# A change to a kernel

A Trainium2 kernel in raw Bass. Each change is traced through the code before it is run; then its result is given, and at the end why.

## The inputs

From the reference program:

~~~python
D_MODEL = 1024
BATCH = 1
SEQ = 256
DEPTH = 1
HEAD_DIM = 64
BLOCK_Q = 128
N_SB_HEADS = 4
DIL_PATTERNS = ((128, 1), (512, 4), (2048, 16))
N_DIL_GROUPS = len(DIL_PATTERNS)
N_DIL_HEADS = 4
N_FOX_HEADS = 4
N_DIFF_HEADS = 4
DIFF_QK_DIM = HEAD_DIM // 2
N_BRANCH = 4
BRANCH_WIDTH = 4 * HEAD_DIM
D_FF = 4 * D_MODEL
RMS_EPS = 1e-6
N_ALIBI = N_DIL_GROUPS * N_DIL_HEADS + N_DIFF_HEADS
SB_W = N_SB_HEADS * HEAD_DIM
DIL_W = N_DIL_GROUPS * N_DIL_HEADS * HEAD_DIM
FOX_W = N_FOX_HEADS * HEAD_DIM
DIFF_QK_W = N_DIFF_HEADS * 2 * DIFF_QK_DIM
DIFF_V_W = N_DIFF_HEADS * HEAD_DIM
GATE_W = N_BRANCH * D_MODEL
SPLIT_SIZES = (SB_W,) * 3 + (DIL_W,) * 3 + (FOX_W,) * 3 + (N_FOX_HEADS,) + (DIFF_QK_W, DIFF_QK_W, DIFF_V_W) + (GATE_W,)
D_IN = sum(SPLIT_SIZES)
SPLIT_OFFSETS = tuple(sum(SPLIT_SIZES[:i + 1]) for i in range(len(SPLIT_SIZES) - 1))
DEPTH_2 = 2
N_A_LAYERS = DEPTH_2 // 2
N_B_LAYERS = DEPTH_2 - N_A_LAYERS
RET_HEADS = 4
RET_CHUNK = 128
NSA_HEADS = 16
def setup_inputs(seed=0):
    out = dict(first_inputs(seed))
    for name, value in second_inputs(seed + 1).items():
        if name != "x":
            out[name + "_2"] = value
    return out
def setup_inputs(seed=0):
    import zlib
    import numpy as np
    out = dict(_drawn_inputs(seed))
    spreads = {}
    factors = {'lambda_q2': 3.128, 'lambda_k2': 2.994}
    for name, (base, spread) in spreads.items():
        noise = np.random.default_rng([zlib.crc32(name.encode()), seed]).standard_normal(out[name].shape)
        drawn = base * np.exp(spread * noise) if base else spread * noise
        out[name] = __import__('jax').numpy.asarray(drawn.astype(out[name].dtype))
    for name, factor in factors.items():
        out[name] = (out[name] * factor).astype(out[name].dtype)
    return out
~~~

## The kernel

This version passes the check below. Parts that the changes do not touch are left out, as marked.

~~~python
from contextlib import ExitStack
import numpy as np
import concourse.bass as bass
from concourse import mybir
F32 = mybir.dt.float32
F32R = mybir.dt.float32r
ALU = mybir.AluOpType
ACT = mybir.ActivationFunctionType
AX_X = mybir.AxisListType.X
P = 128
SEQ = 256
D = 1024
KT = D // P
TT = SEQ // P
HD = 64
# ... lines 16 to 21 left out
N_CMP, CMP_LEN, CMP_STRIDE, CMP_HIDDEN = 15, 32, 16, 256
# ... lines 23 to 31 left out
START = {}
# ... lines 33 to 39 left out
GROUP = {}
# ... lines 41 to 47 left out
        self.const, self.step, self.it = const, step, it
# ... lines 49 to 65 left out
        at = At(at)
    if at.const > 0 or at.step > 0:
        engine.wait_ge(semaphore, at.value)
def build(nc, io):
    with ExitStack() as ctx:
        def sb(name, shape, dt=F32, where=None):
            return (where or ctx).enter_context(nc.sbuf_tensor(name, shape, dt))
        def sem(name):
            return ctx.enter_context(nc.semaphore(name))
        raw = sb("raw", [P, SLOTS, CHUNK])
        wh = sb("wh", [P, SLOTS, CHUNK], F32R)
        wl = sb("wl", [P, SLOTS, CHUNK], F32R)
        x = sb("x", [P, TT, D])
        hh = sb("hh", [P, KT, SEQ], F32R)
        hl = sb("hl", [P, KT, SEQ], F32R)
        ident = sb("ident", [P, P])
        gains = sb("gains", [P, len(NORMS) + 1, KT])
        sums = sb("sums", [P, 2 * TT])
        means = sb("means", [P, TT])
        rstd = sb("rstd", [P, TT])
# ... lines 86 to 92 stand in the diff
        w2v = sb("w2v", [P, 2, HD])
        b_f = sb("b_f", [4, 1])
        lams = sb("lams", [P, 4, 32])
        lam = sb("lam", [P, 8])
        lamp = sb("lamp", [P, 2, 32])
        diff_g = sb("diff_g", [P, HD])
        negmax = sb("negmax", [P, 8, 8])
        rowsum = sb("rowsum", [P, 8, 8])
        coef = sb("coef", [P, 8, 8])
        small = sb("small", [P, 8, 8])
        def arena(*tensors):
            with ExitStack() as scope:
                return [sb(n, s, dt, scope) for n, s, dt in tensors]
        xn, = arena(("xn", [P, TT, D], F32))
        def arena_after(used, *tensors):
            with ExitStack() as scope:
                sb(f"skip_{tensors[0][0]}", [P, used // 4], F32, scope)
# ... lines 110 to 118 stand in the diff
        ysh1, ysl1 = arena_after(after_gate, ("ysh1", [P, KT, SEQ], F32R), ("ysl1", [P, KT, SEQ], F32R))
        hid1h, hid1l, r1, grow1 = arena(("hid1h", [P, 32, SEQ], F32R), ("hid1l", [P, 32, SEQ], F32R),
                                        ("r1", [P, 2, 2, 2, SEQ], F32), ("grow1", [P, D], F32))
# ... lines 122 to 130 left out
        (ksw, vsw, nbias, cbias, ys2, relb, hot, stripsb, kct, vct, peb, hidc, pe_in, gate_n, o_n, gate_f) = arena(
            ("ksw", [HD, 2, GROUPS, SEQ], F32), ("vsw", [P, 2, TT, CW], F32), ("nbias", [P, 16, SEQ], F32),
            ("cbias", [P, TT, 16, N_CMP], F32), ("ys2", [P, TT, D], F32), ("relb", [33, 16], F32),
            ("hot", [33, 384], F32), ("stripsb", [16, 384], F32), ("kct", [HD, 60], F32),
            ("vct", [N_CMP, GROUPS, HD], F32), ("peb", [P, 2, 2], F32), ("hidc", [P, 2, 2, 60], F32),
# ... lines 136 to 138 left out
        nq, ns, npt = arena_after(after_nsa, ("nq", [HD, 4, 4, SEQ], F32), ("ns", [P, 2, 6 * CW], F32),
                                  ("npt", [P, 3, 512], F32))
        kvh, kvl, rgh, rgl = arena_after(after_nsa, ("kvh", [P, KT, SEQ], F32R), ("kvl", [P, KT, SEQ], F32R),
                                         ("rgh", [P, 2, 16, 62], F32R), ("rgl", [P, 2, 16, 62], F32R))
        t2, w_gate, cmp_s = arena_after(30 * 1024, ("t2", [P, GROUPS, SEQ], F32), ("w_gate", [P, KT, 48], F32),
                                        ("cmp_s", [62, 2, CW], F32))
        wgh, wgl = arena_after(12 * 1024, ("wgh", [P, KT, 48], F32R), ("wgl", [P, KT, 48], F32R))
        ysh2, ysl2, mixed1, growb = arena_after(after_nsa, ("ysh2", [P, KT, SEQ], F32R), ("ysl2", [P, KT, SEQ], F32R),
                                                ("mixed1", [P, TT, D], F32), ("growb", [P, D], F32))
        acc = [ctx.enter_context(nc.psum_tensor(f"acc{i}", [P, 512], F32)) for i in range(2)]
        aux = ctx.enter_context(nc.psum_tensor("aux", [P, 6, 512], F32))
        full = [sem(f"full{i}") for i in range(SLOTS)]
        hi_ready, lo_ready = sem("hi_ready"), sem("lo_ready")
        mm_done = sem("mm_done")
        acc_out = [sem("acc_out0"), sem("acc_out1")]
# ... lines 154 to 160 stand in the diff
        bias_in = [sem("bias_in0"), sem("bias_in1")]
        v_ready = sem("v_ready")
        scores_done, scores_out = sem("scores_done"), sem("scores_out")
        probs_max, probs_ready = sem("probs_max"), sem("probs_ready")
        probs_turned, pt_ready, pv_done, o_out = sem("probs_turned"), sem("pt_ready"), sem("pv_done"), sem("o_out")
# ... lines 166 to 171 stand in the diff
        relu_out, sq_ready, hid_hi, hid_lo = sem("relu_out"), sem("sq_ready"), sem("hid_hi"), sem("hid_lo")
        rot_out = sem("rot_out")
        ret_const = sem("ret_const")
# ... lines 175 to 230 left out
        def mm(*args, start=False, stop=False):
            return nc.tensor.matmul(*args, start=start, stop=stop)
        def product_t(pe, c, g, ah, al, ready=None):
            c, g = (c if isinstance(c, At) else At(c)), (g if isinstance(g, At) else At(g))
            take(pe, c)
            bank, s = claim(pe, g), c.mod(SLOTS)
            for sub in range(2):
                out = bank[:, sub * SEQ:(sub + 1) * SEQ]
                for k in range(KT):
                    if ready and sub == 0:
                        pe.wait_ge(*ready(k))
                    cols = slice(k * CW + sub * P, k * CW + (sub + 1) * P)
                    mm(out, wh[:, s, cols], ah[:, k, :], start=(k == 0))
                    mm(out, wh[:, s, cols], al[:, k, :])
                    last = mm(out, wl[:, s, cols], ah[:, k, :], stop=(k == KT - 1))
            last.then_inc(mm_done, 1)
        def product_n(pe, c, g, ah, al, k0=0, nk=KT, total=KT, ready=None):
# ... lines 248 to 252 left out
            for t in range(TT):
                out = bank[:, t * CW:(t + 1) * CW]
                tok = slice(t * P, (t + 1) * P)
                for kk in range(nk):
# ... lines 257 to 264 left out
                    last = nc.tensor.matmul(out, al[:, k, tok], wh[:, s, cols], start=False,
                                            stop=(k == total - 1), skip_group_check=True)
            last.then_inc(mm_done, 1)
        def norm_act_squares(act, n, x_waits):
            for t in range(TT):
                for s, v in x_waits(t):
                    act.wait_ge(s, v)
                nc.scalar.activation(xn[:, t, :], x[:, t, :], ACT.Square,
                                     accum_out=sums[:, t:t + 1]).then_inc(squares, 1)
        def norm_pool(pool, n):
            for t in range(TT):
                pool.wait_ge(squares, TT * n + t + 1)
                nc.gpsimd.tensor_scalar(means[:, t:t + 1], sums[:, t:t + 1], 1.0 / D, EPS, ALU.mult, ALU.add
                                        ).then_inc(rstd_step, 1)
                rstd_steps[0] += 1
# ... lines 280 to 296 stand in the diff
            for k in range(KT):
                if k % 2 == 0:
# ... lines 299 to 301 left out
        def norm_dve_lo(dve, count, slot, dst, hi):
            for k in range(KT):
                if k % 2 == 0:
                    dve.wait_ge(norm_hi, KT * count + k + 2)
                nc.vector.scalar_tensor_tensor(dst[:, k, :], aux[:, k // 2, (k % 2) * SEQ:(k % 2 + 1) * SEQ],
                                               gains[:, slot, k:k + 1], hi[:, k, :].bitcast(F32),
                                               ALU.mult, ALU.subtract).then_inc(norm_lo, 1)
# ... lines 309 to 311 left out
        batches1 = ["sb", "d0", "d1", "d2", "fox", "diff0", "diff1"]
        block = ctx.enter_context(nc.Block())
        @block.sync
        def _(sp):
            for t in range(TT):
                sp.dma_start(x[:, t, :], io["x"][t * P:(t + 1) * P]).then_inc(x_in[t], 16)
            sp.dma_start(ident[:], io["ident"]).then_inc(const_in, 16)
            sp.dma_start(gains[:], io["gains"]).then_inc(const_in, 16)
            for s in range(SLOTS):
                sp.dma_start(raw[:, s, :], io["stream"][s]).then_inc(full[s], 16)
                if s == 0:
# ... lines 323 to 329 stand in the diff
                    c = At(s, SLOTS, it)
                    wait(sp, lo_ready, c - (SLOTS - 1))
                    sp.dma_start(raw[:, s, :], io["stream"][bass.ds(c.value, 1)].rearrange("a p n -> p (a n)")
                                 ).then_inc(full[s], 16)
            sp.wait_ge(post_done, 4 * TT)
            sp.dma_start(io["out"].rearrange("(t p) d -> p t d", p=P), x[:]).then_inc(y_out, 16)
            sp.wait_ge(y_out, 16)
        @block.gpsimd
        def _(pool):
            g = nc.gpsimd
            def load(dst, src, s):
                pool.dma_start(dst, src).then_inc(s, 16)
            g.memset(mhalf[:], -0.5).then_inc(setup, 1)
            g.memset(small[:, 6, 0:1], 0.0).then_inc(hid_lo, 1)
            g.memset(small[:, 6, 1:2], 0.0).then_inc(hid_lo, 1)
            pool.wait_ge(setup, 1)
            g.memset(psums[:, :, 4:5], EPS).then_inc(setup, 1)
# ... lines 347 to 352 stand in the diff
            pool.wait_ge(ro_sq, 1)
            g.tensor_scalar(small[:, 0, :], small[:, 1, :], 1.0 / HD, EPS, ALU.mult, ALU.add).then_inc(rstd_step, 1)
            rstd_steps[0] += 1
            pool.wait_ge(rstd_step, rstd_steps[0])
# ... lines 357 to 380 left out
            for h in range(RET_HEADS):
# ... lines 382 to 390 left out
                g.tensor_scalar(small[:, 3, 0:2], small[:, 4, 0:2], 1.0 / RET_DV, EPS, ALU.mult, ALU.add
                                ).then_inc(rstd_step, 1)
                rstd_steps[0] += 1
                pool.wait_ge(rstd_step, rstd_steps[0])
                g.tensor_tensor(small[:, 5, 0:2], small[:, 3, 0:2], mhalf[:, 0:2], ALU.pow).then_inc(ro_r, 1)
            def post(n):
                pool.wait_ge(post_step, n + 1)
                g.tensor_tensor(rstd[:], psum1[:], mhalf[:, 0:TT], ALU.pow).then_inc(post_r, 1)
# ... lines 399 to 422 left out
            for t, n in ((0, first_late), (1, N_CMP)):
                key = CMP_LEN - 1 + P * (1 - t)
                ins = g.tensor_copy(cbias[:, t, :, 0:n], nbias[:, :, key:key + CMP_STRIDE * (n - 1) + 1:CMP_STRIDE])
            ins.then_inc(cb_out, 1)
# ... lines 427 to 435 left out
        def _(act):
# ... lines 437 to 440 left out
            norm_act_hi(act, 0, 0, 0, hh)
            for c in range(1, AHEAD):
                split_hi(act, c)
            def forget_act():
# ... lines 445 to 447 left out
                a.activation(fz[:, 1], fz[:, 0], ACT.Abs).then_inc(f_e, 1)
                act.wait_ge(f_e, 1)
                a.activation(fz[:, 1], fz[:, 1], ACT.Exp, scale=-1.0).then_inc(f_e, 1)
                act.wait_ge(f_e, 2)
                a.activation(fz[:, 1], fz[:, 1], ACT.Ln, bias=1.0).then_inc(f_e, 1)
            def q_out(p):
                g = GROUP["qkv"] + 3 * p
                act.wait_ge(mm_done, 3 * p + 1)
                wait(act, scores_done, p - 1)
                bank = acc[g % 2]
# ... lines 458 to 464 stand in the diff
                else:
                    act.wait_ge(scores_done, 5)
                    for head in range(4):
                        for comp in range(2):
                            ins = a.activation(q_b[0:32, (p + comp) % 2, head, :],
                                               bank[32 * head:32 * head + 32, comp * SEQ:(comp + 1) * SEQ],
                                               ACT.Copy, scale=32 ** -0.5)
                    ins.then_inc(acc_out[g % 2], 1)
# ... lines 473 to 478 left out
            def exps(b):
# ... lines 480 to 489 left out
                for t in range(TT):
                    for h in range(4):
                        w = P * (t + 1)
                        lo = h * P if t == 0 else 512 + h * SEQ
                        ins = a.activation(s_b1[:, lo:lo + w], s_b1[:, lo:lo + w], ACT.Exp,
                                           bias=negmax[:, b, 4 * t + h:4 * t + h + 1],
                                           accum_out=rowsum[:, b, 4 * t + h:4 * t + h + 1])
                ins.then_inc(probs_ready, 1)
            def pt_out(b):
                for j in range(3):
                    act.wait_ge(probs_turned, 3 * b + j + 1)
                    a.activation(pt_b1[:, j, :], aux[:, (3, 4, 0)[j], :], ACT.Copy).then_inc(pt_ready, 1)
            for p in range(6):
# ... lines 503 to 514 left out
                if p == 1:
                    pt_out(0)
# ... lines 517 to 529 left out
            pt_out(5)
            split_hi(act, c + 4)
            gate_out(At(c + 1))
# ... lines 533 to 541 stand in the diff
                    split_hi(act, cc + 3)
                    gate_out(cc)
            for k in range(KT):
# ... lines 545 to 549 left out
            for j in range(4):
                act.wait_ge(mix_ready, j + 1)
                a.activation(hh[:, 2 * j:2 * j + 2, :], gate[:, 2 * j:2 * j + 2, :], ACT.Copy).then_inc(norm_hi, 1)
# ... lines 553 to 589 left out
            for h in range(RET_HEADS):
                c0, g0 = START["ret"] + 6 * h, GROUP["ret"] + 6 * h
                for i in range(6):
# ... lines 593 to 596 left out
                    if i in (2, 3):
                        act.wait_ge(mm_done, c0 + i + 1)
# ... lines 599 to 601 left out
                    if i in (4, 5):
                        act.wait_ge(mm_done, c0 + i + 1)
# ... lines 604 to 613 left out
            def post(n, name, per, junk):
                c0, g0 = START[name], GROUP[name]
                for cb in range(4):
                    for i in range(per):
                        split_hi(act, c0 + per * cb + i + 3)
                    act.wait_ge(mm_done, c0 + per * (cb + 1))
# ... lines 620 to 666 left out
            def n_exps(b):
# ... lines 668 to 671 left out
                for t in range(TT):
                    for h in range(4):
                        w = P * (t + 1)
                        lo = h * P if t == 0 else 512 + h * SEQ
                        ins = a.activation(ns[:, b % 2, lo:lo + w], ns[:, b % 2, lo:lo + w], ACT.Exp,
                                           bias=negmax[:, b % 4, 4 * t + h:4 * t + h + 1],
                                           accum_out=rowsum[:, b % 4, 4 * t + h:4 * t + h + 1])
                ins.then_inc(n_exp, 1)
# ... lines 680 to 684 left out
            def nq_out(i):
# ... lines 686 to 688 left out
                for half in range(2):
                    ins = a.activation(nq[:, i].rearrange("p (s h) (t n) -> p s h t n", h=2, t=2)[:, :, half],
# ... lines 691 to 693 left out
                ins.then_inc(acc_out[g % 2], 1)
# ... lines 695 to 722 left out
            norm(6, 0, 5, hh, lambda t: [(post_done, 2 * TT + t + 1)])
# ... lines 724 to 726 left out
        def _(dve):
            v = nc.vector
            steps = [0]
            def chain(ins):
                steps[0] += 1
# ... lines 732 to 743 stand in the diff
            dve.wait_ge(wf_ready, 1)
            v.tensor_tensor(wfl[:], w_f[:], wfh[:].bitcast(F32), ALU.subtract).then_inc(wf_ready, 1)
            def forget_z():
# ... lines 747 to 752 stand in the diff
                v.tensor_scalar(cum[:, 0], cum[:, 1], -1.0, None, ALU.mult).then_inc(cum_out, 1)
                dve.wait_ge(act_step, 1)
                chain(v.tensor_tensor(lam[:, 4:5], lam[:, 2:3], lam[:, 3:4], ALU.subtract))
                chain(v.tensor_scalar(lam[:, 5:6], lam[:, 4:5], LAMBDA_INIT, -1.0, ALU.add, ALU.mult))
            def k_out(p):
                g = GROUP["qkv"] + 3 * p + 1
                dve.wait_ge(mm_done, 3 * p + 2)
                wait(dve, scores_done, p - 1)
# ... lines 761 to 767 stand in the diff
                    dve.wait_ge(scores_done, 5)
                    for head in range(4):
                        for comp in range(2):
                            ins = v.tensor_copy(k_b[0:32, (p + comp) % 2, head, :],
                                                bank[32 * head:32 * head + 32, comp * SEQ:(comp + 1) * SEQ])
                    ins.then_inc(acc_out[g % 2], 1)
            def heads(ap):
                return ap.rearrange("p (h n) -> p h n", h=4)
            def softmax_in(b):
# ... lines 777 to 781 left out
                ins = v.tensor_tensor(s_b1[:, 512:1536].rearrange("p (h n) -> p h n", h=4),
                                      aux[:, 1:3, :].rearrange("p a (h n) -> p (a h) n", h=2), bias, ALU.add)
                ins.then_inc(scores_out, 1)
                dve.wait_ge(scores_out, b + 1)
                if b == 0:
# ... lines 787 to 789 left out
                    for tt in range(TT):
                        for h in range(4):
# ... lines 792 to 794 left out
                            ins = v.tensor_tensor_scan(seg, seg, seg, 0.0, ALU.add, ALU.max)
# ... lines 796 to 808 left out
            def attn_out(b):
# ... lines 810 to 814 left out
                elif b == 4:
                    chain(v.reciprocal(coef[:, 4, :], rowsum[:, 4, :]))
                    v.tensor_tensor(cols(ys1, 2), o_bank(), per_row(coef[:, 4, :]), ALU.mult).then_inc(o_out, 1)
                elif b == 5:
                    chain(v.reciprocal(coef[:, 5, :], rowsum[:, 5, :]))
                    v.tensor_tensor(og_of(0), o_bank(), per_row(coef[:, 5, :]), ALU.mult).then_inc(o_out, 1)
                else:
                    chain(v.reciprocal(coef[:, 6, :], rowsum[:, 6, :]))
                    chain(v.tensor_scalar(coef[:, 7, :], coef[:, 6, :], lam[:, 5:6], None, ALU.mult))
                    v.tensor_tensor(og_of(1), o_bank(), per_row(coef[:, 7, :]), ALU.mult).then_inc(o_out, 1)
            def dilated():
# ... lines 826 to 829 left out
                for i in range(3):
                    ins = v.tensor_tensor(small[:, 2 + i, :], m, negmax[:, 1 + i, :], ALU.subtract)
                ins.then_inc(sb_c, 1)
                dve.wait_ge(act_step, 2)
                for i in range(3):
                    ins = v.tensor_tensor(small[:, 5 + i, :], small[:, 2 + i, :], rowsum[:, 1 + i, :], ALU.mult)
# ... lines 836 to 839 left out
                for i in range(3):
                    ins = v.tensor_tensor(coef[:, i, :], small[:, 2 + i, :], small[:, 6, :], ALU.mult)
                chain(ins)
                for i in range(3):
                    ins = v.tensor_tensor(og_of(i), og_of(i), per_row(coef[:, i, :]), ALU.mult)
# ... lines 845 to 847 left out
            def differential():
# ... lines 849 to 856 left out
                v.tensor_tensor(cols(ys1, 3), og_of(1), per_row(small[:, 3, :]), ALU.mult).then_inc(ys_ready, 1)
# ... lines 858 to 888 left out
            def mix_lo(j):
                dve.wait_ge(norm_hi, KT + j + 1)
                v.tensor_tensor(hl[:, 2 * j:2 * j + 2, :], gate[:, 2 * j:2 * j + 2, :],
                                hh[:, 2 * j:2 * j + 2, :].bitcast(F32), ALU.subtract).then_inc(norm_lo, 1)
            for n in range(4):
                for j in range(4):
# ... lines 895 to 905 left out
                    v.tensor_tensor(gg, gg, branch_bank(m), ALU.mult).then_inc(branch_out, 1)
# ... lines 907 to 915 left out
            def add_to_x(name, per):
                c0, g0 = START[name], GROUP[name]
                for cb in range(4):
                    for i in range(per):
                        split_lo(dve, c0 + per * cb + i + 3)
                    g = g0 + cb
                    dve.wait_ge(mm_done, c0 + per * (cb + 1))
# ... lines 923 to 925 left out
            def lo_part(slot, dst, hi, before):
                for k in range(KT):
                    if k % 2 == 0:
                        dve.wait_ge(norm_hi, before + k + 2)
                    v.scalar_tensor_tensor(dst[:, k, :], aux[:, k // 2, (k % 2) * SEQ:(k % 2 + 1) * SEQ],
# ... lines 931 to 937 stand in the diff
                    c = At(START["up"] + s, 4, it)
                    n = At(s, 4, it)
# ... lines 940 to 944 left out
                    v.tensor_tensor(r1[:, s % 2, 1], rr, rr, ALU.mult).then_inc(sq_ready, 1)
            add_to_x("down", 4)
            dve.wait_ge(rstd_ready, 3 * TT)
            dve.wait_ge(grow_in[0], 16)
# ... lines 949 to 955 stand in the diff
                for kk in range(4):
                    if kk % 2 == 0:
# ... lines 958 to 960 left out
            for h in range(RET_HEADS):
                c0, g0 = START["ret"] + 6 * h, GROUP["ret"] + 6 * h
                for i in range(6):
                    split_lo(dve, c0 + i + 3)
                    g = g0 + i
                    if i < 2:
                        dve.wait_ge(mm_done, c0 + i + 1)
                        wait(dve, rot_out, 2 * h + i)
                        both = acc[g % 2][:].rearrange("p (a n) -> p a n", a=2)
                        v.tensor_tensor(ra[:, 0], both, cs[:, 0:1, :].broadcast_to([P, 2, SEQ]), ALU.mult)
                        v.tensor_tensor(ra[:, 1], both, cs[:, 1:2, :].broadcast_to([P, 2, SEQ]), ALU.mult
# ... lines 972 to 974 left out
                    if i == 2:
# ... lines 976 to 978 left out
                        v.tensor_tensor(rst[:, SEQ:384], aux[:, 0, SEQ:384], decay[:, h, 0:P], ALU.mult).then_inc(st_out, 1)
                for t in range(TT):
# ... lines 981 to 985 left out
                    v.scalar_tensor_tensor(ry[:, t, :], aux[:, 3 + t, :], small[:, 5, t:t + 1], rg[:, t, :],
                                           ALU.mult, ALU.mult).then_inc(ro_y, 1)
            yt_lo_out(RET_HEADS - 1)
            def post(n, name, per, mixed, grow):
                c0, g0 = START[name], GROUP[name]
# ... lines 991 to 1008 left out
            def ffn_dve(layer):
# ... lines 1010 to 1012 left out
                def one(c, g, n, m, s):
# ... lines 1014 to 1016 left out
                    v.tensor_tensor(ft[:, s % 2, :], fsil[:, s % 2, :], acc[g.mod(2)][:, SEQ:2 * SEQ], ALU.mult
# ... lines 1018 to 1021 left out
                            s)
                for s in range(20, 22):
# ... lines 1024 to 1034 stand in the diff
            def t2_take(i):
                g = g0 + i
                dve.wait_ge(mm_done, kv + i + 1)
# ... lines 1038 to 1040 left out
                for half in range(2):
                    for sh in range(2):
                        ins = v.tensor_copy(
                            t2[HD * sh:HD * sh + HD].rearrange("p (s h) n -> p s h n", h=2)[:, :, half, 0:SEQ - sh],
                            bank[HD * half:HD * half + HD, :].rearrange("p (s n) -> p s n", s=2)[:, :, sh:SEQ])
                ins.then_inc(acc_out[g % 2], 1)
                dve.wait_ge(acc_out[g % 2], g // 2 + 1)
                src = t2[:].rearrange("p g (n r) -> p r g n", r=CMP_STRIDE)
                for half in range(2):
                    s_ap = src[:, 0:CMP_STRIDE:2, :, half:half + N_CMP]
# ... lines 1051 to 1059 left out
            def plain_k(i, dst):
                g = g0 + i
                dve.wait_ge(mm_done, kv + i + 1)
                for half in range(2):
                    ins = v.tensor_copy(dst.rearrange("p (s h) n -> p s h n", h=2)[:, :, half, :],
                                        acc[g % 2][HD * half:HD * half + HD, :].rearrange("p (s n) -> p s n", s=2))
                ins.then_inc(acc_out[g % 2], 1)
# ... lines 1067 to 1125 left out
            def n_out(b):
# ... lines 1127 to 1136 left out
                if kind == 0:
                    v.tensor_tensor(dst, o_bank(), per_row(cc), ALU.mult).then_inc(n_o, 1)
                else:
                    tmp = o_n[:].rearrange("p t (h d) -> p t h d", h=4)
                    v.tensor_tensor(tmp, o_bank(), per_row(cc), ALU.mult).then_inc(n_o, 1)
                    dve.wait_ge(n_o, b + 1)
                    ins = v.tensor_tensor(dst, dst, tmp, ALU.add)
                    if b == 11:
                        ins.then_inc(nys_ready, 1)
# ... lines 1146 to 1173 left out
            for k in range(KT):
                if k % 2 == 0:
                    dve.wait_ge(nys_hi, k + 2)
# ... lines 1177 to 1191 stand in the diff
                for k in range(KT):
                    mm(out, h[:, k, :], hh[:, k, :], start=(k == 0))
                    mm(out, h[:, k, :], hl[:, k, :])
                    last = mm(out, l[:, k, :], hh[:, k, :], stop=(k == KT - 1))
                return last
            def scores(b):
                p = min(b, 5)
                group_out(pe, GROUP["qkv"] + 3 * p)
                group_out(pe, GROUP["qkv"] + 3 * p + 1)
                wait(pe, scores_out, b)
# ... lines 1202 to 1220 stand in the diff
                for j in range(3):
                    for h in range(4):
                        src = s[:, h * P:(h + 1) * P] if j == 0 else s[:, 512 + h * SEQ + (j - 1) * P:512 + h * SEQ + j * P]
                        tr = nc.tensor.transpose(aux[:, (3, 4, 0)[j], h * P:(h + 1) * P], src, ident[:])
                    tr.then_inc(turned_sem, 1)
            def turn(b):
                turn_probs(s_b1, probs_ready, b + 1, probs_turned)
            def pv(b):
# ... lines 1229 to 1231 left out
                for h in range(4):
                    vh = lambda kt: v_b[:, p % 2, kt, h * HD:(h + 1) * HD]
                    if h == 0:
                        pe.wait_ge(pt_ready, 3 * b + 3)
                    mm(aux[:, 5, h * HD:(h + 1) * HD], pt_b1[:, 0, h * P:(h + 1) * P], vh(0), start=True, stop=True)
                    out = aux[:, 5, 256 + h * HD:256 + (h + 1) * HD]
                    mm(out, pt_b1[:, 1, h * P:(h + 1) * P], vh(0), start=True)
                    last = mm(out, pt_b1[:, 2, h * P:(h + 1) * P], vh(1), stop=True)
                last.then_inc(pv_done, 1)
            for p in range(6):
# ... lines 1242 to 1245 left out
                product_t(pe, 3 * p + 1, GROUP["qkv"] + 3 * p + 1, hh, hl)
                if p > 1:
                    turn(p - 1)
                product_n(pe, 3 * p + 2, GROUP["qkv"] + 3 * p + 2, hh, hl)
# ... lines 1250 to 1255 left out
            product_t(pe, c, g, hh, hl)
            turn(5)
            product_t(pe, c + 1, g + 1, hh, hl)
# ... lines 1259 to 1266 stand in the diff
                    product_t(pe, At(c + 4 + s, 4, it), At(g + 4 + s, 4, it), hh, hl)
            def turn_ys(ys, sem_, ready):
                pe.wait_ge(ready, 1)
                for k in range(KT):
                    for t in range(TT):
                        c0 = (k % 2) * SEQ + t * P
                        tr = nc.tensor.transpose(aux[:, k // 2, c0:c0 + P], ys[:, t, k * P:(k + 1) * P], ident[:])
                    if k % 2:
                        tr.then_inc(sem_, 1)
            turn_ys(ys1, ys_turned, ys_ready)
            for n in range(4):
# ... lines 1278 to 1280 left out
                for j in range(4):
# ... lines 1282 to 1287 left out
                    for sub in range(2):
                        out = bank[:, sub * SEQ:(sub + 1) * SEQ]
                        for k in range(2):
# ... lines 1291 to 1295 left out
                            last = mm(out, wl[:, s, w], ysh1[:, 2 * n + k, :], stop=(k == 1))
                    last.then_inc(branch_done if j < 3 else mm_done, 1)
# ... lines 1298 to 1313 left out
            def turn_head(h):
                pe.wait_ge(ro_y, 2 * h + 2)
                wait(pe, yt_lo, 4 * h)
                for kk in range(4):
                    for t in range(TT):
                        cc = (kk % 2) * SEQ + t * P
                        tr = nc.tensor.transpose(aux[:, 1 + kk // 2, cc:cc + P], ry[:, t, kk * P:(kk + 1) * P], ident[:])
                    if kk % 2:
                        tr.then_inc(ry_turned, 1)
            for h in range(RET_HEADS):
                c0, g0 = START["ret"] + 6 * h, GROUP["ret"] + 6 * h
# ... lines 1325 to 1333 left out
                for half in range(2):
                    last = mm(aux[:, 0, SEQ:384], rk[:, half, P:SEQ], rq[:, half, P:SEQ], start=(half == 0), stop=(half == 1))
                last.then_inc(st_done, 1)
# ... lines 1337 to 1342 left out
                mm(aux[:, 3, :], rst[:, 0:P], rv[:, 0, :], start=True, stop=True).then_inc(ro_done, 1)
                mm(aux[:, 4, :], rst[:, P:SEQ], rv[:, 0, :], start=True)
                mm(aux[:, 4, :], rst[:, SEQ:384], rv[:, 1, :], stop=True).then_inc(ro_done, 1)
# ... lines 1346 to 1372 left out
            mm(aux[0:16, 4, 0:384], relb[:], hot[:], start=True, stop=True).then_inc(strip_mm, 1)
# ... lines 1374 to 1379 left out
            for i in range(2):
                pe.wait_ge(gath, 4 * (i + 1))
                for ch in range(2):
# ... lines 1383 to 1392 left out
                    last.then_inc(mm_done, 1)
            def turn_cmp(j):
# ... lines 1395 to 1398 left out
                tr.then_inc(cmp_turned, 1)
# ... lines 1400 to 1407 left out
            for g in range(GROUPS):
                for sub in range(2):
                    last = mm(aux[0:N_CMP, 5, g * HD:(g + 1) * HD], hidc[:, 1, sub, g * N_CMP:(g + 1) * N_CMP],
                              w2v[:, sub, :], start=(sub == 0), stop=(sub == 1))
            last.then_inc(cmp_kv, 1)
            for t in range(TT):
                tr = nc.tensor.transpose(aux[:, 3, t * 48:(t + 1) * 48], gate_f[:, t * P:(t + 1) * P], ident[0:48, 0:48])
            tr.then_inc(ng_mm, 1)
            def n_scores_of(b):
# ... lines 1417 to 1420 left out
                for h in range(4):
                    for t in range(TT):
                        toks = slice(t * P, (t + 1) * P)
# ... lines 1424 to 1429 left out
                        last = mm(out, nq[:, g, h, toks], rhs, start=True, stop=True)
                last.then_inc(n_scores, 1)
            def n_turn_of(b):
                pe.wait_ge(n_exp, b + 1)
                s = ns[:, b % 2]
                for j in n_turn_order(b):
                    for h in range(4):
                        if b % 3 == 2:
                            lo = (j * 4 + h) * N_CMP
                            tr = nc.tensor.transpose(aux[0:N_CMP, 3 + j, h * P:(h + 1) * P], s[:, lo:lo + N_CMP], ident[:])
                        else:
                            lo = h * P if j == 0 else 512 + h * SEQ + (j - 1) * P
                            tr = nc.tensor.transpose(n_turn_bank(b, j)[:, h * P:(h + 1) * P], s[:, lo:lo + P], ident[:])
                    tr.then_inc(n_turn, 1)
            def n_pv_of(b):
# ... lines 1445 to 1447 left out
                for h in range(4):
                    o0, o1 = aux[:, 5, h * HD:(h + 1) * HD], aux[:, 5, 256 + h * HD:256 + (h + 1) * HD]
                    if kind == 2:
                        mm(o0, npt[0:N_CMP, 0, h * P:(h + 1) * P], vct[:, g, :], start=True, stop=True)
                        last = mm(o1, npt[0:N_CMP, 1, h * P:(h + 1) * P], vct[:, g, :], start=True, stop=True)
                    else:
# ... lines 1454 to 1456 left out
                        last = mm(o1, npt[:, 2, h * P:(h + 1) * P], vv(1), stop=True)
                last.then_inc(n_pv, 1)
# ... lines 1459 to 1491 left out
def shape_constants():
# ... lines 1493 to 1503 left out
    tok = np.arange(SEQ)
    theta = (1.0 / (f(10000.0) ** np.linspace(0.0, 1.0, P, dtype=f))).astype(f)
    ang = tok.astype(f)[None, :] * theta[:, None]
    rel = tok[None, :] - np.arange(P)[:, None]
    log_gamma = np.log(1.0 - 2.0 ** (-5.0 - np.arange(RET_HEADS)))
    decay = np.stack([np.where(rel >= 0, np.exp(np.maximum(rel, 0) * g), 0.0) / 16.0 for g in log_gamma], axis=1)
    def one_hot(d):
        hot = np.zeros((33,) + d.shape, f)
        for b in range(32):
            hot[b] = (t5_bucket(d) == b) & (d >= 0)
        hot[32] = d < 0
# ... lines 1515 to 1521 stand in the diff
    }
def k_tiles(w, c0, k0=0, nk=KT, cols=CW):
    part = w[k0 * P:(k0 + nk) * P, c0:c0 + cols].reshape(nk, P, cols).transpose(1, 0, 2).reshape(P, nk * cols)
    if part.shape[1] == CHUNK:
        return part
    return np.concatenate([part, np.zeros((P, CHUNK - part.shape[1]), part.dtype)], axis=1)
def lay_out(a):
    w = a["w_in"][0]
    off = np.cumsum([0, 256, 256, 256, 768, 768, 768, 256, 256, 256, 4, 256, 256, 256, 4096])
    qa, ka, va, qb, kb, vb, qc, kc, vc, ff, qd, kd, vd, gates = off[:14]
    def by_component(c0):
        m = w[:, c0:c0 + CW].reshape(D, 4, 2, 32).transpose(0, 2, 1, 3).reshape(D, CW)
# ... lines 1534 to 1546 left out
        for c0 in (CW * h, D + CW * h):
# ... lines 1548 to 1570 left out
        return np.stack([m, m], axis=2)
# ... lines 1572 to 1588 left out
def program(nc, arrays):
    io = {n: nc.dram_tensor(f"in_{n}", v.shape, F32, kind="ExternalInput").ap() for n, v in arrays.items()}
    io["strip"] = nc.dram_tensor("strip", (16, 384), F32, kind="Internal").ap()
    io["out"] = nc.dram_tensor("y", (SEQ, D), F32, kind="ExternalOutput").ap()
# ... lines 1593 to 1603 left out
~~~

## The check

Each version is built for the chip and then run in the instruction-level simulator with its race detector on. The run must end, and the outputs must be finite and agree with the reference within bounds. A version can fail by a data race, a semaphore race, a deadlock, NaN or inf, wrong values, a read of memory that it has not written, or a refusal by the build. The simulator fills memory that was never written with NaN and refuses most reads of bytes that still belong to an earlier tile.

## Change 1, to the kernel above

~~~diff
--- before.py
+++ after.py
@@ -86,7 +86,6 @@
         mhalf = sb("mhalf", [P, 8])
         psums = sb("psums", [P, TT, 5])
         psum1 = sb("psum1", [P, TT])
-        scale_d = sb("scale_d", [P, TT, P])
         w_f = sb("w_f", [P, KT, 4])
         wfh, wfl = sb("wfh", [P, KT, 4], F32R), sb("wfl", [P, KT, 4], F32R)
         w2k = sb("w2k", [P, 2, HD])
@@ -110,9 +109,8 @@
                 return [sb(n, s, dt, scope) for n, s, dt in tensors]
         gate, = arena(("gate", [P, 32, SEQ], F32))
         after_xn, upper, after_gate = 8 * 1024, 16 * 1024, 32 * 1024
-        fz, cum, pick = arena_after(after_xn, ("fz", [4, 2, SEQ], F32), ("cum", [4, 2, SEQ], F32),
-                                    ("pick", [4, 4, SEQ], F32))
-        q_b, k_b = arena_after(upper, ("q_b", [HD, 2, 4, SEQ], F32), ("k_b", [HD, 2, 4, SEQ], F32))
+        fz, cum = arena_after(after_xn, ("fz", [4, 2, SEQ], F32), ("cum", [4, 2, SEQ], F32))
+        q_b, k_b = arena_after(upper, ("q_b", [HD + 2, 2, 4, SEQ], F32), ("k_b", [HD + 2, 2, 4, SEQ], F32))
         (v_b, s_b1, pt_b1, bias_b, ys1, og) = arena_after(
             after_gate, ("v_b", [P, 2, TT, CW], F32), ("s_b1", [P, 6 * CW], F32), ("pt_b1", [P, 3, 512], F32),
             ("bias_b", [P, 2, 4, SEQ], F32), ("ys1", [P, TT, D], F32), ("og", [P, 3, TT, CW], F32))
@@ -154,7 +152,7 @@
         const_in, table_in = sem("const_in"), sem("table_in")
         x_in = [sem("x_in0"), sem("x_in1")]
         setup = sem("setup")
-        squares, rstd_step, rstd_ready, diag_ready = sem("squares"), sem("rstd_step"), sem("rstd_ready"), sem("diag_ready")
+        squares, rstd_step, rstd_ready, xn_ready = sem("squares"), sem("rstd_step"), sem("rstd_ready"), sem("xn_ready")
         turned, norm_hi, norm_lo = sem("turned"), sem("norm_hi"), sem("norm_lo")
         dve_step = sem("dve_step")
         act_step = sem("act_step")
@@ -166,6 +164,7 @@
         sb_l, sb_c, sb_e = sem("sb_l"), sem("sb_c"), sem("sb_e")
         wf_ready, f_done, f_in, f_e, cum_out = (sem("wf_ready"), sem("f_done"), sem("f_in"), sem("f_e"),
                                                 sem("cum_out"))
+        cum_in = sem("cum_in")
         ys_ready, ys_turned, ys_hi, ys_lo = sem("ys_ready"), sem("ys_turned"), sem("ys_hi"), sem("ys_lo")
         branch_done, branch_out = sem("branch_done"), sem("branch_out")
         mix_sum, mix_ready = sem("mix_sum"), sem("mix_ready")
@@ -280,17 +279,17 @@
                 pool.wait_ge(rstd_step, rstd_steps[0])
                 nc.gpsimd.tensor_tensor(rstd[:, t:t + 1], means[:, t:t + 1], mhalf[:, 0:1], ALU.pow
                                         ).then_inc(rstd_ready, 1)
-        def norm_dve_diagonals(dve, n):
+        def norm_dve_scale(dve, n):
             for t in range(TT):
                 dve.wait_ge(rstd_ready, TT * n + t + 1)
-                nc.vector.tensor_scalar(scale_d[:, t, :], ident[:], rstd[:, t:t + 1], None,
-                                        ALU.mult).then_inc(diag_ready, 1)
+                nc.vector.tensor_scalar(xn[:, t, :], x[:, t, :], rstd[:, t:t + 1], None,
+                                        ALU.mult).then_inc(xn_ready, 1)
         def norm_pe(pe, m):
             for t in range(TT):
-                pe.wait_ge(diag_ready, TT * m + t + 1)
+                pe.wait_ge(xn_ready, TT * m + t + 1)
                 for k in range(KT):
                     c0 = (k % 2) * SEQ + t * P
-                    tr = mm(aux[:, k // 2, c0:c0 + P], x[:, t, k * P:(k + 1) * P], scale_d[:, t, :], start=True, stop=True)
+                    tr = nc.tensor.transpose(aux[:, k // 2, c0:c0 + P], xn[:, t, k * P:(k + 1) * P], ident[:])
                     if t == TT - 1 and k % 2:
                         tr.then_inc(turned, 1)
         def norm_act_hi(act, n, count, slot, dst):
@@ -323,7 +322,7 @@
                     for dst, src in ((w_f[:], io["w_f"]), (b_f[:], io["b_forget"].rearrange("(n a) -> n a", a=1)),
                                      (lams[:], io["lams"].rearrange("(a m) n -> a m n", a=1).broadcast_to([P, 4, 32])),
                                      (diff_g[:], io["diff_g"].rearrange("(a n) -> a n", a=1).broadcast_to([P, HD])),
-                                     (pick[:], io["pick"]), (w2k[:], io["w2k"]), (w2v[:], io["w2v"])):
+                                     (w2k[:], io["w2k"]), (w2v[:], io["w2v"])):
                         sp.dma_start(dst, src).then_inc(table_in, 16)
             with sp.Fori(1, N_CHUNKS // SLOTS) as it:
                 for s in range(SLOTS):
@@ -347,6 +346,9 @@
             norm_pool(pool, 0)
             load(bias_b[:, 0], io["bias1"][0], bias_in[0])
             load(bias_b[:, 1], io["bias1"][1], bias_in[1])
+            pool.wait_ge(cum_out, 1)
+            load(q_b[HD:HD + 1, 0, :, :], cum[:, 0, :], cum_in)
+            load(k_b[HD + 1:HD + 2, 0, :, :], cum[:, 1, :], cum_in)
             for b in range(2, 7):
                 pool.wait_ge(scores_out, b - 1)
                 load(bias_b[:, b % 2], io["bias1"][b], bias_in[b % 2])
@@ -458,7 +460,7 @@
                 if p < 5:
                     for half in range(2):
                         ins = a.activation(
-                            q_b[:, p % 2].rearrange("p (s h) n -> p s h n", h=2)[:, :, half, :],
+                            q_b[0:HD, p % 2].rearrange("p (s h) n -> p s h n", h=2)[:, :, half, :],
                             bank[HD * half:HD * half + HD, :].rearrange("p (s n) -> p s n", s=2),
                             ACT.Copy, scale=HD ** -0.5)
                     ins.then_inc(acc_out[g % 2], 1)
@@ -533,9 +535,9 @@
             split_hi(act, c + 5)
             exps(6)
             gate_out(At(c + 2))
-            pt_out(6)
             split_hi(act, c + 6)
             gate_out(At(c + 3))
+            pt_out(6)
             with act.Fori(0, 3) as it:
                 for s in range(4):
                     cc = At(c + 4 + s, 4, it)
@@ -732,12 +734,12 @@
                 ins.then_inc(dve_step, 1)
                 dve.wait_ge(dve_step, steps[0])
             dve.wait_ge(const_in, 16 * 2)
-            norm_dve_diagonals(dve, 0)
+            norm_dve_scale(dve, 0)
             split_lo(dve, 0)
             norm_dve_lo(dve, 0, 0, hl, hh)
             for c in range(1, AHEAD):
                 split_lo(dve, c)
-            dve.wait_ge(table_in, 16 * 7)
+            dve.wait_ge(table_in, 16 * 6)
             chain(v.tensor_tensor(lamp[:], lams[:, 0:4:2, :], lams[:, 1:4:2, :], ALU.mult))
             chain(v.tensor_reduce(lam[:, 0:2], lamp[:], AX_X, ALU.add))
             v.tensor_copy(wfh[:], w_f[:]).then_inc(wf_ready, 1)
@@ -747,6 +749,8 @@
                 dve.wait_ge(f_done, 1)
                 v.tensor_scalar(fz[:, 0], aux[0:4, 4, 0:SEQ], b_f[:, 0:1], -1.0, ALU.add, ALU.mult).then_inc(f_in, 1)
             def forget_sums():
+                for b in (q_b, k_b):
+                    v.memset(b[HD:HD + 2, 0, :, :], 1.0)
                 dve.wait_ge(f_e, 3)
                 chain(v.scalar_tensor_tensor(fz[:, 0], fz[:, 0], 0.0, fz[:, 1], ALU.max, ALU.add))
                 chain(v.tensor_tensor_scan(cum[:, 1], fz[:, 0], fz[:, 0], 0.0, ALU.add, ALU.max))
@@ -761,7 +765,7 @@
                 bank = acc[g % 2]
                 if p < 5:
                     for half in range(2):
-                        ins = v.tensor_copy(k_b[:, p % 2].rearrange("p (s h) n -> p s h n", h=2)[:, :, half, :],
+                        ins = v.tensor_copy(k_b[0:HD, p % 2].rearrange("p (s h) n -> p s h n", h=2)[:, :, half, :],
                                             bank[HD * half:HD * half + HD, :].rearrange("p (s n) -> p s n", s=2))
                     ins.then_inc(acc_out[g % 2], 1)
                 else:
@@ -931,7 +935,7 @@
                                            gains[:, slot, k:k + 1], hi[:, k, :].bitcast(F32),
                                            ALU.mult, ALU.subtract).then_inc(norm_lo, 1)
             add_to_x("out", 1)
-            norm_dve_diagonals(dve, 1)
+            norm_dve_scale(dve, 1)
             lo_part(1, hl, hh, 12)
             with dve.Fori(0, 4) as it:
                 for s in range(4):
@@ -949,7 +953,7 @@
             for t in range(TT):
                 v.scalar_tensor_tensor(x[:, t, :], x[:, t, :], rstd[:, t:t + 1], grow1[:], ALU.mult,
                                        ALU.mult).then_inc(first_done, 1)
-            norm_dve_diagonals(dve, 3)
+            norm_dve_scale(dve, 3)
             lo_part(2, hl, hh, 20)
             dve.wait_ge(ret_const, 32)
             def yt_lo_out(h):
@@ -1024,11 +1028,11 @@
                     one(At(START[name] + s), At(GROUP[name] + s), At(n0 + s), At(s0 + s), s)
             dve.wait_ge(setup, 2)
             post(0, "ret_out", 2, mixed0, grow0)
-            norm_dve_diagonals(dve, 4)
+            norm_dve_scale(dve, 4)
             lo_part(3, hl, hh, 28)
             ffn_dve(0)
             post(1, "ffn_out_0", 3, mixed2, grow2)
-            norm_dve_diagonals(dve, 5)
+            norm_dve_scale(dve, 5)
             lo_part(6, kvl, kvh, 36)
             lo_part(4, hl, hh, 36 + KT)
             kv, g0 = START["kv"], GROUP["kv"]
@@ -1177,15 +1181,13 @@
                 v.tensor_tensor(ysl2[:, k, :].rearrange("p (t n) -> p t n", t=2), turned_back(k),
                                 ysh2[:, k, :].bitcast(F32).rearrange("p (t n) -> p t n", t=2), ALU.subtract).then_inc(nys_lo, 1)
             post(2, "nsa_out", 1, mixed1, growb)
-            norm_dve_diagonals(dve, 6)
+            norm_dve_scale(dve, 6)
             lo_part(5, hl, hh, 52)
             ffn_dve(1)
             post(3, "ffn_out_1", 3, mixed2, grow2)
         @block.tensor
         def _(pe):
             pe.wait_ge(const_in, 16 * 2)
-            pe.wait_ge(x_in[0], 16)
-            pe.wait_ge(x_in[1], 16)
             norm_pe(pe, 0)
             def few_rows(h, l, n, bank):
                 out = aux[0:n, bank, 0:SEQ]
@@ -1202,19 +1204,17 @@
                 if b:
                     wait(pe, pt_ready, 3 * b if b < 6 else 3 * 6)
                 n = 32 if b > 4 else HD
+                if b == 4:
+                    pe.wait_ge(cum_in, 32)
+                    n = HD + 2
                 q, k = q_b[0:n, b % 2], k_b[0:n, b % 2]
-                if b == 4:
-                    pe.wait_ge(cum_out, 1)
                 for h in range(4):
                     for t in range(TT):
                         w = P * (t + 1)
                         out = (aux[:, 0, h * P:(h + 1) * P] if t == 0 else
                                aux[:, 1 + h // 2, (h % 2) * SEQ:(h % 2 + 1) * SEQ])
                         toks = slice(t * P, (t + 1) * P)
-                        last = mm(out, q[:, h, toks], k[:, h, 0:w], start=True, stop=(b != 4))
-                        if b == 4:
-                            mm(out, cum[:, 0, toks], pick[:, h, 0:w])
-                            last = mm(out, pick[:, h, 0:P], cum[:, 1, 0:w], stop=True)
+                        last = mm(out, q[:, h, toks], k[:, h, 0:w], start=True, stop=True)
                 last.then_inc(scores_done, 1)
             def turn_probs(s, ready, count, turned_sem):
                 wait(pe, ready, count)
@@ -1259,8 +1259,8 @@
             pv(5)
             scores(6)
             product_t(pe, c + 2, g + 2, hh, hl)
+            product_t(pe, c + 3, g + 3, hh, hl)
             turn(6)
-            product_t(pe, c + 3, g + 3, hh, hl)
             pv(6)
             with pe.Fori(0, 3) as it:
                 for s in range(4):
@@ -1515,7 +1515,6 @@
         return hot
     return {
         "ident": np.eye(P, dtype=f), "bias1": np.stack(bias).astype(f),
-        "pick": np.repeat(np.eye(4, dtype=f)[:, :, None], SEQ, axis=2),
         "cs": np.stack([np.cos(ang), np.sin(ang)], axis=1).astype(f), "decay": decay.astype(f),
         "hot": one_hot(SEQ - 1 - np.arange(384)),
         "masked": np.full((1, 16), MASKED, f),
~~~

### Trace

1. Hunks, in order.
- `scale_d` goes (1 KiB per partition freed). `pick` goes. `q_b` and `k_b` become `[HD + 2, 2, 4, SEQ]`.
- `diag_ready` becomes `xn_ready`. Semaphore `cum_in` is new.
- `norm_dve_scale` writes `xn` as `x * rstd`. `norm_pe` transposes `xn` into aux banks 0 to 3.
- The sync queue loads six tables instead of seven.
- The pool waits `cum_out` and issues two DMAs into row 64 of `q_b` and row 65 of `k_b`.
- `q_out` and `k_out` restrict rows to `0:HD`.
- ACT moves `pt_out(6)` after `gate_out(At(c + 3))`. PE moves `turn(6)` after `product_t(pe, c + 3, ...)`.
- DVE waits `table_in` at 96. Six norm calls are renamed. `forget_sums` gains two memsets.
- PE loses two `x_in` waits. `scores(4)` waits `cum_in` at 32 and contracts 66 rows.
- The `pick` constant goes.

2. Arena layout. `gate` covers 32*256*4 = 32768 bytes from offset 0. `xn` covers 0 to 8191. `fz` is 2048 bytes at 8192, and `cum` is 2048 at 10240. `q_b` starts at 16384 and takes 8192 bytes, and `k_b` follows to 32768. The two extra rows are partitions 64 and 65, so bytes per partition do not grow. Removing `pick` leaves 12288 to 16383 unused before `gate`. No space question arises.

3. First norm. ACT writes `xn[:, t, :]` as the Square output and raises `squares`. Does the DVE overwrite race with that? The pool waits `squares` at `TT * n + t + 1`, steps through `rstd_step`, and raises `rstd_ready`. DVE waits `rstd_ready` at 1 for t=0 and 2 for t=1. The Square of that t is complete, so the write is ordered. ACT may still be writing t=1 while DVE writes t=0, but the slices are disjoint.

4. PE dropped its `x_in` waits. Does anything still read `x` early? PE now reads only `xn`, after `pe.wait_ge(xn_ready, TT * m + t + 1)`. DVE reads `x` behind `rstd_ready`, which follows the Square of the same `x[:, t, :]`, itself behind `x_waits(t)`. The exact `x_in` argument of the first ACT call is in a left-out line, but that Square read `x` before the change too. `ident` is covered by `pe.wait_ge(const_in, 16 * 2)`.

5. Norm counts. DVE calls n = 0, 1, 3, 4, 5, 6, six calls and twelve `xn_ready` increments. PE's m is a separate running index, as under `diag_ready`; m = 5 needs 11 and 12. The renamed semaphore has the same number of increments at the same points.

6. `xn` now stays live until PE has transposed it. Does a later arena tenant overwrite it first? After norm 0, `gate_out` writes follow products that PE issues after the transposes. After norm 1, `hid1h` at offset 0 follows the `up` products. After norm 5, `ksw` is `[HD, 2, GROUPS, SEQ]` at offset 0 and comes from the kv products. Each product needs `hh`, or for kv `kvh`, built from the transposed banks. Tenants in the left-out retention and feed-forward arenas cannot be checked; no printed line writes that window.

7. Transposes are legal: `xn`, `ident` and `aux` are all F32, 128 by 128, and one bank receives two k by two t blocks of 128 columns, 512 in all. The values equal the former diagonal product up to rounding.

8. Tables. The list holds `w_f`, `b_f`, `lams`, `diff_g`, `w2k` and `w2v`: six increments of 16, 96, which matches `16 * 6`.

9. New rows. DVE memsets `b[HD:HD + 2, 0, :, :]` to 1.0, start partition 64. Then `chain` calls and finally `cum[:, 0]` raises `cum_out`. The Trainium skill's PSUM page states that the VectorE queue is strict FIFO, and the chained waits stand between. The DMA behind `pool.wait_ge(cum_out, 1)` therefore follows both memsets. `q_b` row 64 becomes `cum[:, 0]` by head and row 65 stays 1. `k_b` row 64 stays 1 and row 65 becomes `cum[:, 1]`. The product adds `cum0[q] + cum1[k]`, exactly what the two `pick` matmuls added. Only `q` is scaled, in rows 0 to 63.

10. Is every one of the 66 rows written under `b == 4`? Slot 4 % 2 = 0, and rows 0 to 63 come from `q_out(4)` and `k_out(4)`, guarded by the two `group_out` calls. Rows 64 and 65 are guarded by `cum_in` at 32. Two DMAs add 16 each, so 32 is reached only when both are whole, as the skill's DMA page requires.

11. DMA shapes: destination `[1, 4, 256]`, source `[4, 256]`, 1024 elements each. Later destination dims stay within one partition, so the partition rule holds. Whether the builder objects to the extra unit dim is not shown. Dtypes agree, both F32.

12. Can the pool's new wait block bias loads 2 to 6? `cum_out` now gates bias 2, used by `softmax_in(2)`. If DVE called `forget_sums` after that, a cycle would form. The DVE call order is left out. `wf_ready` is raised before the attention work, and the wait for `act_step` at 1 here precedes the wait at 2 in `dilated`; neither fixes the place exactly. This stays open, with no printed line making the cycle.

13. Reuse of `cum` bytes. Loop gates from chunk 4 write at 8192 and beyond. They follow `pt_out(6)`, behind PE's scores, which waited `cum_in`. The DMA reads are finished. Batches 5 and 6 rewrite only rows 0 to 31, after `scores_done` 5.

14. Swapped order at the end. PE runs products c+2 and c+3, then `turn(6)`. ACT runs `exps(6)`, gates c+2 and c+3, then `pt_out(6)`. `gate_out(c+3)` needs the product now ahead of the turn; `turn(6)` needs `exps(6)`, already issued. Product c+3 needs the bank freed by gate c+1, and `pv(6)` waits `pt_ready`, which follows the turn. No cycle appears. Gate chunk 3 covers 6144 to 8191, dead `xn`.

15. Weighing. No certain fault shows. The riskiest new access is the 66-row read in `scores(4)`, closed by `pe.wait_ge(cum_in, 32)` behind `cum_out`. The residual risks are the pool's earlier `cum_out` wait and the unit dim in the DMA. A pass is expected.

Verdict before the run: it passes the check (chance of passing: 77 in 100).

### Result

The version passed the check.

## Why change 1 passed

A near version failed with a data race:

~~~text
RaceCondition: Serialization hazard (Pool instruction with Q7 core 4 writing SBUF partitions 64-79 then Pool instruction with Q7 core 0 writing SBUF partitions 64-79): the earlier instruction is Pool instruction #13 and engine Pool is only synchronized with Pool instructions through #12 when the current instruction issues; two Q7 cores both reading, or both writing, the same 16 SBUF partitions at the same time can corrupt data and hang the Pool engine (seen on trn2 hardware). Make the Pool engine wait for the earlier instruction's completion before it issues the current one.
Earlier instruction:
[cut]
~~~

From that version to this one:

~~~diff
--- before.py
+++ after.py
@@ -347,8 +347,4 @@
             load(bias_b[:, 0], io["bias1"][0], bias_in[0])
             load(bias_b[:, 1], io["bias1"][1], bias_in[1])
-            for b in (q_b, k_b):
-                ins = g.memset(b[HD:HD + 2, 0, :, :], 1.0)
-            ins.then_inc(setup, 1)
-            pool.wait_ge(setup, 3)
             pool.wait_ge(cum_out, 1)
             load(q_b[HD:HD + 1, 0, :, :], cum[:, 0, :], cum_in)
@@ -754,4 +750,6 @@
                 v.tensor_scalar(fz[:, 0], aux[0:4, 4, 0:SEQ], b_f[:, 0:1], -1.0, ALU.add, ALU.mult).then_inc(f_in, 1)
             def forget_sums():
+                for b in (q_b, k_b):
+                    v.memset(b[HD:HD + 2, 0, :, :], 1.0)
                 dve.wait_ge(f_e, 3)
                 chain(v.scalar_tensor_tensor(fz[:, 0], fz[:, 0], 0.0, fz[:, 1], ALU.max, ALU.add))
~~~

The new rows begin at partition 64, and something must set them to 1.0 before the DMAs write row 64 of `q_b` and row 65 of `k_b`. In this version VectorE does it: `v.memset(b[HD:HD + 2, 0, :, :], 1.0)` runs first in `forget_sums`, ahead of two chained waits and the `.then_inc(cum_out, 1)`. The pool queue starts the loads of these two rows only after `pool.wait_ge(cum_out, 1)`, and `pe.wait_ge(cum_in, 32)` holds `scores(4)` until both have landed.

The near version put the memsets on Pool, after `norm_pool` and the first two `bias_b` loads. Q7 cores are counted from the start partition of the operand, so a 128-row instruction from partition 0 gives partitions 64-79 to core 4, while a memset that starts at 64 gives them to core 0. The message names exactly that pair of cores, with Pool instruction #13 not waited for. The earlier instruction is likely the last `ALU.pow` into `rstd`, on which Pool itself does not wait; the message is cut before its text. The near version's `pool.wait_ge(setup, 3)` stood after the memsets, too late to order them.

The GPSIMD page adds that consecutive Pool instructions are no barrier between cores.

On a chip. No chip run of this version is shown, and a pass in the simulator leaves that open.

The trace in hindsight. The forecast was right. Step 9 decided it: it put the memsets on VectorE, ahead of `cum_out`, so the loads follow them; step 10 closed the read at `cum_in` 32.



Step 12 left open whether the earlier wait on `cum_out` could close a cycle, since the DVE call order is left out; the run ended, so the simulator found none. Step 11's doubt about the unit dim is settled too: the build accepted it. Steps 4 and 6 rested partly on left-out lines. The Pool core hazard was never weighed, and this change adds no Pool compute instruction, only a wait and two DMAs.

To carry over. When a change adds a Pool compute instruction whose operand starts at a partition other than 0, check that a wait or an explicit drain on Pool covers each earlier Pool instruction in which a different Q7 core also reads, or also writes, the same 16 partitions, since the Q7 cores are counted from the operand's start. A wait placed after the new instruction does not order it.
